# A change to a kernel

A Trainium2 kernel in Tile. Each change is traced through the code before it is run; then its result is given, and at the end why.

## The inputs

From the reference program:

~~~python
D_MODEL = 2048
BATCH = 1
SEQ = 512
DEPTH = 1
HEAD_DIM = 128
CONV_WIDTH = D_MODEL // 2
CONV_GROUPS = CONV_WIDTH // HEAD_DIM
DIL_PAIRS = ((128, 1), (512, 4), (2048, 16))
N_DIL = len(DIL_PAIRS)
HEADS_PER_DIL = (D_MODEL // 2) // HEAD_DIM
N_PAT_HEADS = N_DIL * HEADS_PER_DIL
ATTN_OUT_WIDTH = HEADS_PER_DIL * HEAD_DIM
MIX_WIDTH = CONV_WIDTH + ATTN_OUT_WIDTH
QKV_WIDTH = N_PAT_HEADS * HEAD_DIM
PROJ_WIDTH = 3 * CONV_WIDTH + 3 * QKV_WIDTH
SPLITS = [CONV_WIDTH, 2 * CONV_WIDTH, 3 * CONV_WIDTH,
          3 * CONV_WIDTH + QKV_WIDTH, 3 * CONV_WIDTH + 2 * QKV_WIDTH]
D_FF = 256 * (-(-(8 * D_MODEL) // (3 * 256)))
N_BUCKETS = 32
MAX_DISTANCE = 2048
BLK = 128
LN_EPS = 1e-5
ALPHA = (2 * DEPTH) ** 0.25
BETA = (8 * DEPTH) ** -0.25
kernel_name = "hybrid_conv_dilated_attn_deepnorm_layer"
_drawn_inputs = setup_inputs
def setup_inputs(seed: int = 0) -> dict:
    key = jax.random.key(seed)
    ks = jax.random.split(key, 13)
    f32 = jnp.float32
    col_scale = jnp.concatenate([
        jnp.full((CONV_WIDTH,), BETA, f32),
        jnp.ones((2 * CONV_WIDTH + 2 * QKV_WIDTH,), f32),
        jnp.full((QKV_WIDTH,), BETA, f32)])
    return {
        "x": jax.random.normal(ks[0], (BATCH, SEQ, D_MODEL), f32),
        "w_in": jax.random.normal(ks[1], (DEPTH, D_MODEL, PROJ_WIDTH), f32) * (D_MODEL ** -0.5) * col_scale,
        "conv_mix_w": jax.random.normal(ks[2], (DEPTH, 3, CONV_WIDTH), f32) * (3 ** -0.5),
        "w_out": jax.random.normal(ks[3], (DEPTH, MIX_WIDTH, D_MODEL), f32) * (MIX_WIDTH ** -0.5) * BETA,
        "ln1_g": 1.0 + 0.02 * jax.random.normal(ks[4], (DEPTH, D_MODEL), f32),
        "ln1_b": 0.02 * jax.random.normal(ks[5], (DEPTH, D_MODEL), f32),
        "w_up": jax.random.normal(ks[6], (DEPTH, D_MODEL, 2 * D_FF), f32) * (D_MODEL ** -0.5) * BETA,
        "ffn_conv_w": jax.random.normal(ks[7], (DEPTH, 3, 2 * D_FF), f32) * (3 ** -0.5),
        "ffn_conv_b": 0.02 * jax.random.normal(ks[8], (DEPTH, 2 * D_FF), f32),
        "w_down": jax.random.normal(ks[9], (DEPTH, D_FF, D_MODEL), f32) * (D_FF ** -0.5) * BETA,
        "ln2_g": 1.0 + 0.02 * jax.random.normal(ks[10], (DEPTH, D_MODEL), f32),
        "ln2_b": 0.02 * jax.random.normal(ks[11], (DEPTH, D_MODEL), f32),
        "rel_bias": 0.2 * jax.random.normal(ks[12], (N_BUCKETS, N_PAT_HEADS), f32),
    }
def setup_inputs(seed=0):
    import zlib
    import numpy as np
    out = dict(_drawn_inputs(seed))
    spreads = {}
    factors = {'ln1_g': 7.775,
     'ln1_b': 7.433,
     'ffn_conv_b': 8.0,
     'ln2_g': 8.202,
     'ln2_b': 8.328,
     'rel_bias': 8.0}
    for name, (base, spread) in spreads.items():
        noise = np.random.default_rng([zlib.crc32(name.encode()), seed]).standard_normal(out[name].shape)
        drawn = base * np.exp(spread * noise) if base else spread * noise
        out[name] = __import__('jax').numpy.asarray(drawn.astype(out[name].dtype))
    for name, factor in factors.items():
        out[name] = (out[name] * factor).astype(out[name].dtype)
    return out
~~~

## The kernel

This version passes the check below.

~~~python
import functools
import math
from contextlib import ExitStack
import numpy as np
import concourse.bass as bass
import concourse.tile as tile
from concourse import mybir
from concourse.masks import make_identity
from concourse._compat import with_exitstack
F32 = mybir.dt.float32
F32R = mybir.dt.float32r
AF = mybir.ActivationFunctionType
OP = mybir.AluOpType
AX = mybir.AxisListType
P = 128
D = 2048
S = 512
KT = D // P
NH = 8
NCONV = 8
DFF = 5632
FT = DFF // P
ALPHA = 2.0 ** 0.25
EPS = 1e-5
QSCALE = P ** -0.5
NEG = -3.0e38
BLK = 2048
LA, LB = 383, 255
LTOT = LA + 2 * LB
def _pairs():
    out = []
    for j in range(0, NCONV, 2):
        out += [("u", j, 0), ("c", j, 0), ("b", j, 0)]
    for h in range(0, NH, 2):
        for g in range(3):
            out += [("q", h, g), ("k", h, g), ("v", h, g)]
    return out
def _tile_col(kind, a, g):
    if kind in "ubc":
        return {"u": 0, "b": 8, "c": 16}[kind] + a
    return 24 + {"q": 0, "k": 24, "v": 48}[kind] + g * NH + a
PAIRS = _pairs()
NP1 = len(PAIRS)
UNIT = 1024
NWARM = 6
XS, XL, XF, XR = 4, (0, 0, 1, 4), (1, 2, 3, 6), (7, 9, 11, 12)
HF, HR = 3, (6, 8, 10, 12)
RING = 4
RAWS = 3
PRE1, PRE3 = (1, 5), (1, 5)
PROD = {1: ("A11", "B11", "x1"), 5: ("S1", "T1", "x3"), 6: ("S2", "T2", "x1"), 3: ("S4", "B22", "x3"),
        7: ("S3", "T3", "x1"), 4: ("A22", "T4", "x4"), 2: ("A12", "B21", "x2"),
        "a": ("A11", "B11", "x2"), "b": ("A12", "B21", "x2"), "c": ("A11", "B12", "x3"), "d": ("A12", "B22", "x3"),
        "e": ("S3", "B11", "x4"), "g": ("A22", "B21", "x4"), "f": ("S3", "B12", "x1"), "h": ("A22", "B22", "x1")}
SNAP = {1: ("m", 0), 5: ("m", 1), 7: ("n", 0), 6: ("n", 1)}
MAIN = [1, 5, 6, 3, 7, 4, 2]
LAST = [1, 5, 2, 6, 3, 7, 4]
PLAIN = ["bg", "dh", "e", "f"]
def _plain(seq):
    return isinstance(seq[0], str)
def _banks(q):
    return {"m" if PROD[i][2] in ("x1", "x2") else "n" for i in (q if isinstance(q, str) else [q])}
class Chunks:
    def __init__(self, tiles, j):
        self.tiles, self.j = tiles, j
    def __getitem__(self, at):
        k = at[1]
        if isinstance(k, slice):
            return self.tiles[k.start // 2][:, self.j]
        return self.tiles[k // 2][:, self.j, k % 2]
@with_exitstack
def layer_kernel(ctx: ExitStack, tc: tile.TileContext, xT, x, w_in, w_out, w_up, w_down, cw, fw, lnp, lnc, table,
                 onehot, mask, out):
    nc = tc.nc
    ctx.enter_context(tc.manual_schedule())
    mm = nc.tensor.matmul
    const = ctx.enter_context(tc.tile_pool(name="const", bufs=1))
    wpool = ctx.enter_context(tc.tile_pool(name="wpool", bufs=RING))
    psum = ctx.enter_context(tc.tile_pool(name="psum", bufs=1, space=bass.MemoryType.PSUM))
    dram = ctx.enter_context(tc.tile_pool(name="dram", bufs=1, space=bass.MemoryType.DRAM))
    uid = [0]
    def nm(s):
        uid[0] += 1
        return f"{s}_{uid[0]}"
    def mkpool(stack, name, side="left"):
        return stack.enter_context(tc.tile_pool(name=name, bufs=1, reuse_waits="tile", side=side))
    def bank(i):
        return psum.tile([P, 512], F32, tag=f"bk{i}", name=nm(f"bk{i}"))
    free_banks = list(range(8))
    def get_bank():
        i = free_banks.pop(0)
        return i, bank(i)
    qkv_d = dram.tile([NH, P, 9, S], F32, name="qkv_d")
    yc_d = dram.tile([P, NCONV, S], F32, name="yc_d")
    part_d = dram.tile([4, P, 4, 512], F32, name="part_d")
    n_d = dram.tile([4, P, D], F32, name="n_d")
    act_d = dram.tile([P, FT, S], F32, name="act_d")
    seq_d = dram.tile([3, NH, P, 384], F32, name="seq_d")
    stA_d = dram.tile([NH, S, 2], F32, name="stA_d")
    stB_d = dram.tile([NH, S, 2], F32, name="stB_d")
    ident = const.tile([P, P], F32, name="ident")
    cw_t = const.tile([P, NCONV, 3], F32, name="cw_t")
    fw_t = const.tile([P, 2 * FT, 4], F32, name="fw_t")
    gb_t = const.tile([P, KT, 2], F32, name="gb_t")
    raws, ops, extra = [], [], {}
    st = {"load": 0, "front": 0, "back": 0, "used": 0, "ringed": 0, "freed": 0}
    class Raw:
        def __init__(self, src, cols):
            self.src, self.cols, self.left, self.tile = src, cols, 0, None
            raws.append(self)
    def load_ok():
        n = st["load"]
        return n < len(raws) and (n < RAWS or raws[n - RAWS].left == 0)
    def load_next():
        r = raws[st["load"]]
        r.tile = wpool.tile([P, 2 * UNIT], F32, tag="raw", name=nm("raw"), bufs=RAWS)
        nc.sync.dma_start(r.tile[:, :r.cols], r.src)
        st["load"] += 1
    def tt_tile():
        return wpool.tile([P, UNIT], F32, tag="tt", name=nm("tt"), bufs=3)
    class Op:
        def __init__(self, kind, parts, box=None, ext=0):
            self.kind, self.parts, self.box, self.ext = kind, parts, box, ext
            for r, _ in parts:
                r.left += 1
            ops.append(self)
        def view(self, i):
            r, o = self.parts[i]
            while r.tile is None:
                assert load_ok()
                load_next()
            return r.tile[:, o:o + UNIT]
        def front(self):
            v = [self.view(i) for i in range(len(self.parts))]
            if self.kind[0] == "T":
                self.src = tt_tile()
                prev = v[1] if len(v) > 1 else self.box["T1" if self.kind == "T2" else "T2"]
                nc.vector.tensor_sub(self.src, v[0], prev)
                self.box[self.kind] = self.src
            else:
                self.src = v[0]
            if self.ext:
                self.hi = extra[self.ext].tile([P, UNIT], F32R, name=nm("ehi"))
                self.lo = extra[self.ext].tile([P, UNIT], F32R, name=nm("elo"))
            else:
                self.hi = wpool.tile([P, UNIT], F32R, tag="whi", name=nm("whi"), bufs=RING)
                self.lo = wpool.tile([P, UNIT], F32R, tag="wlo", name=nm("wlo"), bufs=RING)
            nc.scalar.activation(self.hi, self.src, AF.Copy)
        def back(self):
            nc.vector.tensor_sub(self.lo, self.src, self.hi.bitcast(F32))
            for r, _ in self.parts:
                r.left -= 1
    def back_upto(n):
        while st["back"] < n:
            ops[st["back"]].back()
            st["back"] += 1
    def pump(upto=None):
        while upto is None or st["front"] < upto:
            while load_ok():
                load_next()
            i = st["front"]
            if i >= len(ops):
                return
            op = ops[i]
            if (op.ext not in extra) if op.ext else (st["ringed"] - st["freed"] >= RING):
                return
            op.front()
            st["front"] += 1
            if not op.ext:
                st["ringed"] += 1
            back_upto(st["front"] - 1)
    def take():
        i = st["used"]
        if st["front"] <= i:
            pump()
        assert st["front"] > i
        back_upto(i + 1)
        st["used"] += 1
        return ops[i]
    def free(op):
        if not op.ext:
            st["freed"] += 1
        pump()
    def wino_ops(src, p, seq):
        if set(seq) <= {1, 2}:
            for q in seq:
                Op("B", [(Raw(src[p, q - 1][:, :UNIT], UNIT), 0)])
            return
        if _plain(seq):
            rows = {}
            for q in seq:
                i, j = int(PROD[q[0]][1][1]) - 1, int(PROD[q[0]][1][2]) - 1
                if i not in rows:
                    rows[i] = Raw(src[p, i], 2 * UNIT)
                Op("B", [(rows[i], j * UNIT)])
            return
        ra, rb = Raw(src[p, 0], 2 * UNIT), Raw(src[p, 1], 2 * UNIT)
        b11, b12, b21, b22 = (ra, 0), (ra, UNIT), (rb, 0), (rb, UNIT)
        parts = {"B11": [b11], "B21": [b21], "B22": [b22], "T1": [b12, b11], "T2": [b22], "T3": [b12, b22],
                 "T4": [b21]}
        box = {}
        for q in seq:
            k = PROD[q][1]
            Op(k, parts[k], box)
    def tm_ops(src, ext=0):
        r = Raw(src, 2 * UNIT)
        for i in range(2):
            Op("W", [(r, i * UNIT)], None, ext)
    def plan(n, nplain, npre):
        pl, wi = range(nplain), range(nplain, nplain + npre)
        seqs = [(p, [1], True) for p in wi] + [(p, ["a", "c"], True) for p in pl] + [(p, [2], True) for p in wi]
        seqs += [(p, PLAIN, False) for p in pl]
        for p in range(nplain, n):
            seqs.append((p, [q for q in (LAST if p == n - 1 else MAIN) if p >= nplain + npre or q > 2], False))
        return seqs
    plan1, plan3 = plan(NP1, *PRE1), plan(FT, *PRE3)
    for p, seq, _ in plan1:
        wino_ops(w_in, p, seq)
    for c in range(4):
        tm_ops(w_out[0, c])
        tm_ops(w_out[1, c])
    for c in range(4):
        tm_ops(w_out[2, c])
    for c in range(4):
        tm_ops(w_out[3, c], 1 if c < 2 else 0)
    for p, seq, _ in plan3:
        wino_ops(w_up, p, seq)
    NQ = FT // 4
    for q in range(NQ):
        for c in range(4):
            tm_ops(w_down[q, c], 2 if q == NQ - 1 and c < 2 else 0)
    def split(hi, lo, src):
        nc.scalar.activation(hi, src, AF.Copy)
        nc.vector.tensor_sub(lo, src, hi.bitcast(F32))
    pending = []
    def later(n, fn):
        pending.append([n, fn])
    def tick(n=1):
        for e in pending:
            e[0] -= n
        due = [e for e in pending if e[0] <= 0]
        pending[:] = [e for e in pending if e[0] > 0]
        for e in due:
            e[1]()
    def flush():
        while pending:
            tick(100)
    pairb = {}
    def region(p, name):
        rg = pairb.setdefault(p, {})
        b = "m" if name in ("x1", "x2") else "n"
        if b not in rg:
            rg[b + "i"], rg[b] = get_bank()
        return rg[b][:, 256:] if name in ("x1", "x3") else rg[b][:, :256]
    def product(p, q, X, last):
        op = take()
        for q in q if isinstance(q, str) else [q]:
            xn, _, reg = PROD[q]
            xh, xl = X[xn]
            first = not _banks(q) & set(pairb.get(p, {}))
            ps = region(p, reg)
            for k in range(8):
                w = slice(k * P, (k + 1) * P)
                mm(ps, op.hi[:, w], xh[:, k], start=first and k == 0, stop=False, skip_group_check=True)
                mm(ps, op.hi[:, w], xl[:, k], start=False, stop=False, skip_group_check=True)
                mm(ps, op.lo[:, w], xh[:, k], start=False, stop=last and k == 7, skip_group_check=True)
        return op
    kept = {}
    def run_pre(pl, X, keep, hook):
        pre = [(p, q) for p, seq, early in pl if early for q in seq]
        for i, (p, q) in enumerate(pre):
            free(product(p, q, X, False))
            if i == len(pre) - 4:
                for r in sorted({p for p, q in pre if q == "a"}):
                    kept[r] = keep()
                    for j, reg in enumerate(("x2", "x3")):
                        nc.scalar.activation(kept[r][:, j], region(r, reg), AF.Copy)
            hook()
    def run_plain(pl, X, otile, done, hook):
        def finish(p):
            o = otile()
            for i, reg in ((0, "x2"), (2, "x3")):
                nc.scalar.activation(o[:, i], region(p, reg), AF.Copy)
            for i, j, reg in ((1, 0, "x4"), (3, 1, "x1")):
                nc.vector.tensor_add(o[:, i], region(p, reg), kept[p][:, j])
            free_banks.extend((pairb[p]["ni"], pairb[p]["mi"]))
            del pairb[p]
            done(p, o)
        for p, seq, pre in pl:
            if pre or not _plain(seq):
                continue
            for i, q in enumerate(seq):
                op = product(p, q, X, not _banks(q) & set().union(*map(_banks, seq[i + 1:])))
                if i == len(seq) - 1:
                    later(2, functools.partial(finish, p))
                free(op)
                tick()
                hook()
    def run_pairs(pl, X, stile, otile, bands, done, hook=None):
        for p, seq, pre in pl:
            if pre or _plain(seq):
                continue
            sn = {b: stile(b).rearrange("p (a t) -> p a t", a=2) for b in "mn"}
            def snap(q):
                b, i = SNAP[q]
                nc.scalar.activation(sn[b][:, i], region(p, PROD[q][2]), AF.Copy)
            if 1 not in seq:
                snap(1)
            box = {"todo": 2}
            def combine(p, b, sn, box):
                if "o" not in box:
                    box["o"] = otile()
                bands(p, box["o"], b, pairb[p][b], sn[b])
                free_banks.append(pairb[p][b + "i"])
                box["todo"] -= 1
                if box["todo"] == 0:
                    del pairb[p]
                    done(p, box["o"])
            sent = set()
            for i, q in enumerate(seq):
                left = set(seq[i + 1:])
                op = product(p, q, X, not _banks(q) & set().union(*map(_banks, left)))
                if q in SNAP:
                    snap(q)
                for b, need in (("m", {7, 2, 5}), ("n", {3, 4, 6, 7})):
                    if b not in sent and not need & left:
                        sent.add(b)
                        later(2, functools.partial(combine, p, b, sn, box))
                free(op)
                tick()
                if hook:
                    hook(p, q)
    def schedule(at):
        n = [0]
        def hook():
            for fn in at.get(n[0], []):
                fn()
            n[0] += 1
        return hook
    def tm_unit(banks, Y, k0, ts, first, last, op):
        for i in range(2):
            yh, yl = Y[k0 + i]
            w = slice(i * 512, (i + 1) * 512)
            for n, t in enumerate(ts):
                tt = slice(t * P, (t + 1) * P)
                mm(banks[n], yh[:, tt], op.hi[:, w], start=first and i == 0, stop=False)
                mm(banks[n], yh[:, tt], op.lo[:, w], start=False, stop=False)
                mm(banks[n], yl[:, tt], op.hi[:, w], start=False, stop=last and i == 1)
    def tm_use(banks, Y, k0, first, last):
        op = take()
        tm_unit(banks, Y, k0, range(4), first, last, op)
        free(op)
    def put(X, name, ks, src):
        nc.scalar.activation(X[name][0][:, ks], src, AF.Copy)
    def low(X, name, ks, src):
        nc.vector.tensor_sub(X[name][1][:, ks], src, X[name][0][:, ks].bitcast(F32))
    def s_raw(pool, n):
        return [pool.tile([P, 2, 2, 256], F32, tag=f"{n}_{i}", name=nm(n)) for i in range(4)]
    def s_alloc(X, pools):
        for n in ("S2", "S4"):
            tiles = [None] * 4
            X[n] = (Chunks(tiles, 0), Chunks(tiles, 1))
        X["pools"] = pools
    def s_first(X, raw, k):
        ks = slice(k, k + 2)
        a11, a21, a22 = raw["S2"][k // 2][:, 0], raw["S4"][k // 2][:, 0], raw["S4"][k // 2][:, 1]
        s3 = tt_tile().rearrange("p (s t) -> p s t", t=256)[:, :2]
        put(X, "A22", ks, a22)
        nc.vector.tensor_sub(s3, a21, a11)
        put(X, "S3", ks, s3)
        low(X, "A22", ks, a22)
        low(X, "S3", ks, s3)
    def s_rest(X, raw, k):
        ks = slice(k, k + 2)
        (a11, a12), (a21, a22) = ([raw[n][k // 2][:, j] for j in range(2)] for n in ("S2", "S4"))
        v = tt_tile().rearrange("p (s t) -> p s t", t=256)
        w = tt_tile().rearrange("p (s t) -> p s t", t=256)
        s1, s2, s4 = v[:, :2], v[:, 2:], w[:, :2]
        nc.vector.tensor_add(s1, a21, a22)
        put(X, "S1", ks, s1)
        nc.vector.tensor_sub(s2, s1, a11)
        nc.vector.tensor_sub(s4, a12, s2)
        for n in ("S2", "S4"):
            X[n][0].tiles[k // 2] = X["pools"][n].tile([P, 2, 2, 256], F32R, tag=f"{n}_{k // 2}", name=nm(n))
        put(X, "S2", ks, s2)
        put(X, "S4", ks, s4)
        low(X, "S1", ks, s1)
        low(X, "S2", ks, s2)
        low(X, "S4", ks, s4)
    def xtile(pool, n):
        return tuple(pool.tile([P, 8, 256], F32R, tag=n + s, name=nm(n + s)) for s in "hl")
    ph1 = ExitStack()
    xp = mkpool(ph1, "xp")
    X = {n: xtile(xp, n) for n in ("A11", "A12", "S1")}
    raw = {n: s_raw(xp, n) for n in ("S2", "S4")}
    X.update((n, xtile(xp, n)) for n in ("S3", "A22"))
    s_alloc(X, {"S2": xp, "S4": xp})
    tps = ExitStack()
    tp = mkpool(tps, "tp1", "right")
    def x_load(i, k):
        nc.sync.dma_start(raw["S2"][k // 2][:, i], xT[:, i, k:k + 2])
    def x_split(i, k):
        n = ("A11", "A12")[i]
        split(X[n][0][:, k:k + 2], X[n][1][:, k:k + 2], raw["S2"][k // 2][:, i])
    wt = tt_tile()[:, :256 + P]
    nc.vector.memset(wt, 0.0)
    nc.scalar.activation(ident[:, 0:1], wt[:, 0:1], AF.Copy)
    i, b = get_bank()
    for _ in range(NWARM):
        mm(b[:, :256], wt[:, :P], wt[:, P:], start=True, stop=True)
    free_banks.insert(0, i)
    def x2_load(i):
        nc.sync.dma_start(raw["S4"][i], xT[:, 2:4, 2 * i:2 * i + 2])
    x_load(0, 0)
    load_next()
    for k in range(2, 8, 2):
        x_load(0, k)
    load_next()
    load_next()
    x2_load(0)
    x_split(0, 0)
    pump(1)
    back_upto(1)
    for k in range(2, 8, 2):
        x_split(0, k)
    pump()
    todo = {}
    def plan_work(i, fn, *args):
        todo.setdefault(i, []).append(functools.partial(fn, *args))
    for i in range(1, 4):
        plan_work(XL[i], x2_load, i)
    for i in range(4):
        plan_work(2 + i // 2, x_load, 1, 2 * i)
        plan_work(XS + i // 2, x_split, 1, 2 * i)
        plan_work(XF[i], s_first, X, raw, 2 * i)
        plan_work(XR[i], s_rest, X, raw, 2 * i)
    hook = schedule(todo)
    def keep1():
        return tp.tile([P, 2, 256], F32, tag="kp", name=nm("kp"), bufs=PRE1[0])
    run_pre(plan1, X, keep1, hook)
    make_identity(nc, ident)
    nc.sync.dma_start(cw_t, cw)
    nc.sync.dma_start(fw_t, fw)
    nc.sync.dma_start(gb_t, lnc)
    def stile1(b):
        return tp.tile([P, 512], F32, tag="s" + b, name=nm("s" + b), bufs=2)
    def otile1():
        return tp.tile([P, 4, 256], F32, tag="o", name=nm("o"), bufs=3)
    def bias_setup(g=0):
        if g == 0:
            held["tb"] = tp.tile([32, 3 * NH], F32, name="tb")
            nc.gpsimd.dma_start(held["tb"], table)
        a, b = [0, LA, LA + LB, LTOT][g:g + 2]
        v = otile1().rearrange("p a b -> p (a b)")
        oh, mk = v[:32, 0:b - a], v[:NH, 512:512 + b - a]
        nc.gpsimd.dma_start(oh, onehot[:, a:b])
        nc.gpsimd.dma_start(mk, mask[:, a:b])
        def finish():
            i, ps = get_bank()
            mm(ps[:NH, :b - a], held["tb"][:, g * NH:(g + 1) * NH], oh, start=True, stop=True)
            nc.vector.tensor_add(mk, ps[:NH, :b - a], mk)
            free_banks.append(i)
            nc.gpsimd.dma_start(seq_d[g, :, :, :b - a], mk[:, None].to_broadcast([NH, P, b - a]))
            if g < 2:
                later(2, lambda: bias_setup(g + 1))
        later(4, finish)
    def bands(p, o, b, ps, sn):
        dst = o[:, 0::3] if b == "m" else o[:, 1:3]
        nc.vector.tensor_add(dst, ps.rearrange("p (a t) -> p a t", a=2), sn)
    def bands1(p, o, b, ps, sn):
        if PAIRS[p][2] == 0:
            return bands(p, o, b, ps, sn)
        ov = o.rearrange("p a t -> p (a t)").rearrange("p (f r m) -> p f r m", f=2, r=4)
        for i in range(2):
            f, h = (i, i) if b == "m" else (i, 1 - i)
            nc.vector.tensor_add(ov[:, f, :, 64 * h:64 * h + 64],
                                 ps[:, 256 * i:256 * i + 256].rearrange("p (m r) -> p r m", r=4),
                                 sn[:, i].rearrange("p (m r) -> p r m", r=4))
    held = {}
    def taps(dst, src, w):
        for sh in (1, 2):
            nc.vector.scalar_tensor_tensor(dst[:, sh:], src[:, :S - sh], w[:, 2 - sh:3 - sh], dst[:, sh:],
                                           op0=OP.mult, op1=OP.add)
    def done1(p, o):
        kind, a, g = PAIRS[p]
        o = o.rearrange("p (f h) t -> p f (h t)", f=2)
        if kind == "u":
            held["u"] = o
        elif kind == "c":
            nc.vector.tensor_mul(o, o, held["u"])
            cc = held["u"]
            for f in range(2):
                nc.scalar.activation(cc[:, f], o[:, f], AF.Copy, scale=cw_t[:, a + f, 2:3])
                later(1 + f, functools.partial(taps, cc[:, f], o[:, f], cw_t[:, a + f]))
            held["c"] = cc
        elif kind == "b":
            nc.vector.tensor_mul(o, o, held["c"])
            nc.gpsimd.dma_start(yc_d[:, a:a + 2], o)
            if a == NCONV - 2:
                bias_setup()
        else:
            slot = 6 + g if kind == "v" else 2 * g + (kind == "k")
            nc.gpsimd.dma_start(qkv_d[a:a + 2, :, slot, :].rearrange("h p t -> p h t"), o)
    run_plain(plan1, X, otile1, done1, hook)
    run_pairs(plan1, X, stile1, otile1, bands1, done1)
    ph1.close()
    ybs, yas, ycs, ats = ExitStack(), ExitStack(), ExitStack(), ExitStack()
    at = mkpool(ats, "at")
    H = {}
    def a_load(h, eng):
        d = H[h] = {}
        d["qk"] = at.tile([P, 6, S], F32, tag="qk", name=nm("qk"), bufs=2)
        d["ba"] = at.tile([P, 384], F32, tag="ba", name=nm("ba"))
        d["bb"] = at.tile([P, 256], F32, tag="bb", name=nm("bb"))
        eng.dma_start(d["qk"], qkv_d[h, :, 0:6, :])
        def toep(g, off, n):
            s = seq_d[g, h]
            return bass.AP(tensor=s.tensor, offset=s.offset + off, ap=[[383, P], [1, n]])
        eng.dma_start(d["ba"][:, 0:P], toep(0, 255, P))
        eng.dma_start(d["ba"][:, P:], toep(0, 127, 256))
        eng.dma_start(d["bb"][:, :P], toep(1, 127, P))
        eng.dma_start(d["bb"][:, P:], toep(2, 127, P))
    def a_loadv(h, eng):
        H[h]["v"] = at.tile([P, 3, S], F32, tag="v", name=nm("v"))
        eng.dma_start(H[h]["v"], qkv_d[h, :, 6:9, :])
    def yc_load(q):
        r = at.tile([P, 4, S], F32, tag="pt", name=nm("ycr"))
        (nc.sync if q else nc.gpsimd).dma_start(r, yc_d[:, 4 * q:4 * q + 4])
        return r
    a_load(0, nc.gpsimd)
    ycr = [yc_load(0)]
    flush()
    tps.close()
    yap = mkpool(yas, "yap", "right")
    ya = [yap.tile([P, 2, S], F32R, tag=f"S2_{i}", name=nm("ya")) for i in range(4)]
    ybp = mkpool(ybs, "ybp", "right")
    yb = ybp.tile([P, 2, 4, S], F32R, name="yb")
    ycp = mkpool(ycs, "ycp", "right")
    yc = [ycp.tile([P, 4, S], F32R, name=nm("yc")) for _ in range(4)]
    Y = []
    for hi, lo in ((yc[0], yc[1]), (yc[2], yc[3])):
        Y += [(hi[:, i], lo[:, i]) for i in range(4)]
    Y += [(ya[i][:, 0], ya[i][:, 1]) for i in range(4)] + [(yb[:, 0, i], yb[:, 1, i]) for i in range(4)]
    def a_scores(h):
        d = H[h]
        qk, ba, bb = d["qk"], d["ba"], d["bb"]
        SA = d["SA"] = at.tile([P, 4, 256], F32, tag="SA", name=nm("SA"), bufs=2)
        SB = d["SB"] = at.tile([P, 4, 256], F32, tag="SB", name=nm("SB"), bufs=2)
        sx = d["st"] = at.tile([P, 2, 8, 2], F32, tag="st", name=nm("st"), bufs=2)
        for pr in range(2):
            ps = bank(4 + pr)
            for i in range(2):
                n = 2 * pr + i
                lo = 0 if n else P
                mm(ps[:, i * 256 + lo:(i + 1) * 256], qk[:, 0, n * P:(n + 1) * P],
                   qk[:, 1, (n - 1) * P + lo:(n + 1) * P], start=True, stop=True)
            if pr == 0:
                nc.vector.scalar_tensor_tensor(SA[:, 0:2].rearrange("p a b -> p (a b)")[:, P:], ps[:, P:], QSCALE,
                                               ba, op0=OP.mult, op1=OP.add)
            else:
                nc.vector.scalar_tensor_tensor(
                    SA[:, 2:4], ps.rearrange("p (a b) -> p a b", a=2), QSCALE,
                    ba[:, None, P:].to_broadcast([P, 2, 256]), op0=OP.mult, op1=OP.add)
        for pr in range(2):
            ps = bank(6 + pr)
            for i in range(2):
                r = 2 * pr + i
                rs = slice(r * P, (r + 1) * P)
                for g in range(2):
                    o = i * 256 + g * P
                    mm(ps[:, o:o + P], qk[:, 2 + 2 * g, rs], qk[:, 3 + 2 * g, rs], start=True, stop=True)
            nc.vector.scalar_tensor_tensor(
                SB[:, 2 * pr:2 * pr + 2], ps.rearrange("p (a b) -> p a b", a=2), QSCALE,
                bb[:, None, :].to_broadcast([P, 2, 256]), op0=OP.mult, op1=OP.add)
        nc.vector.tensor_reduce(sx[:, 0, 0:1, 0], SA[:, 0, P:], axis=AX.X, op=OP.max, negate=True)
        nc.vector.tensor_reduce(sx[:, 0, 1:4, 0], SA[:, 1:], axis=AX.X, op=OP.max, negate=True)
        nc.vector.tensor_reduce(sx[:, 0, 4:8, 0], SB, axis=AX.X, op=OP.max, negate=True)
        for n in range(4):
            lo = 0 if n else P
            nc.scalar.activation(SA[:, n, lo:], SA[:, n, lo:], AF.Exp, bias=sx[:, 0, n, 0:1],
                                 accum_out=sx[:, 0, n, 1:2])
        for n in range(4):
            nc.scalar.activation(SB[:, n], SB[:, n], AF.Exp, bias=sx[:, 0, 4 + n, 0:1],
                                 accum_out=sx[:, 0, 4 + n, 1:2])
        with nc.allow_non_contiguous_dma(reason="softmax statistics"):
            nc.gpsimd.dma_start(stA_d[h].rearrange("(n i) s -> i n s", n=4), sx[:, 0, 0:4, :])
            nc.gpsimd.dma_start(stB_d[h].rearrange("(m r) s -> m r s", r=4), sx[:, 0, 4:8, :])
            nc.gpsimd.dma_start(sx[:, 1, 0:4, :], stB_d[h].rearrange("(n i) s -> i n s", n=4))
            nc.gpsimd.dma_start(sx[:, 1, 4:8, :], stA_d[h].rearrange("(m r) s -> m r s", r=4))
    def a_norm(h):
        d = H[h]
        sx = d["st"]
        w = at.tile([P, 8, 8], F32, tag="sw", name=nm("sw"), bufs=2)
        nmx, dd, ez, zz, f = w[:, 0], w[:, 1:3], w[:, 3:5], w[:, 5], w[:, 6]
        nc.vector.tensor_tensor(nmx, sx[:, 0, :, 0], sx[:, 1, :, 0], op=OP.min)
        for i in range(2):
            nc.vector.tensor_sub(dd[:, i], nmx, sx[:, i, :, 0])
        nc.scalar.activation(dd, dd, AF.Exp)
        nc.vector.tensor_mul(ez, dd, sx[:, :, :, 1])
        nc.vector.tensor_add(zz, ez[:, 0], ez[:, 1])
        nc.vector.reciprocal(zz, zz)
        nc.vector.tensor_mul(f, dd[:, 0], zz)
        for n in range(4):
            lo = 0 if n else P
            nc.vector.tensor_scalar(d["SA"][:, n, lo:], d["SA"][:, n, lo:], f[:, n:n + 1], None, op0=OP.mult)
        for n in range(4):
            nc.vector.tensor_scalar(d["SB"][:, n], d["SB"][:, n], f[:, 4 + n:5 + n], None, op0=OP.mult)
    def a_tr(h):
        d = H[h]
        pt = d["pt"] = at.tile([P, 16, P], F32, tag="pt", name=nm("pt"))
        vt = d["vt"] = at.tile([P, 12, P], F32, tag="vt", name=nm("vt"))
        for g in range(3):
            ps = bank(4 + g)
            for i in range(4):
                nc.tensor.transpose(ps[:, i * P:(i + 1) * P], d["v"][:, g, i * P:(i + 1) * P], ident)
            nc.scalar.activation(vt[:, 4 * g:4 * g + 4].rearrange("p a b -> p (a b)"), ps, AF.Copy)
        for q in range(4):
            ps = bank(4 + (3 + q) % 4)
            src = d["SA"] if q < 2 else d["SB"]
            lo = P if q == 0 else 0
            for i in range(lo // P, 4):
                n, s = 2 * (q % 2) + i // 2, (i % 2) * P
                nc.tensor.transpose(ps[:, i * P:(i + 1) * P], src[:, n, s:s + P], ident)
            dst = pt[:, 4 * q:4 * q + 4].rearrange("p a b -> p (a b)")
            if q % 2 == 0:
                nc.scalar.activation(dst[:, lo:], ps[:, lo:], AF.Copy)
            else:
                nc.vector.tensor_copy(dst, ps)
    def a_pv(h):
        d = H[h]
        pt, vt = d["pt"], d["vt"]
        pa, pb = bank(4), bank(5)
        for n in range(4):
            o = slice(n * P, (n + 1) * P)
            if n:
                mm(pa[:, o], vt[:, n - 1], pt[:, 2 * n], start=True, stop=False)
            mm(pa[:, o], vt[:, n], pt[:, 2 * n + 1], start=(n == 0), stop=True)
        for r in range(4):
            o = slice(r * P, (r + 1) * P)
            mm(pb[:, o], vt[:, 4 + r], pt[:, 8 + 2 * r], start=True, stop=False)
            mm(pb[:, o], vt[:, 8 + r], pt[:, 9 + 2 * r], start=False, stop=True)
        sa = at.tile([P, S], F32, tag="sa", name=nm("sa"))
        nc.scalar.activation(sa, pa, AF.Copy)
        nc.vector.tensor_add(sa.rearrange("p (m r) -> p m r", r=4), pb.rearrange("p (r m) -> p m r", r=4),
                             sa.rearrange("p (m r) -> p m r", r=4))
        split(Y[NCONV + h][0], Y[NCONV + h][1], sa)
    xv = x.rearrange("(t p) d -> t p d", p=P)
    fl = {"n": 0, "banks": None}
    def fill():
        n = fl["n"]
        c, u = divmod(n, 4)
        fl["n"] += 1
        if u == 0:
            fl["banks"] = [bank(t) for t in range(4)]
        banks = fl["banks"]
        if n >= 16:
            tm_use(banks, Y, NCONV + 2 * u, u == 0, u == 1)
            return
        if u == 0:
            for t in range(4):
                fl[t] = at.tile([P, 512], F32, tag="xc", name=nm("xc"), bufs=4)
                nc.gpsimd.dma_start(fl[t], xv[t, :, c * 512:(c + 1) * 512])
        tm_use(banks, Y, 2 * u, u == 0, u == 3)
    def partial_out():
        n = fl["n"]
        if n % 4 or n > 16:
            return
        for t in range(4):
            nc.vector.scalar_tensor_tensor(fl[t], fl[t], ALPHA, fl["banks"][t], op0=OP.mult, op1=OP.add)
            nc.gpsimd.dma_start(part_d[t, :, n // 4 - 1], fl[t])
    def yc_split(q):
        for i in range(2):
            ks = slice(2 * i, 2 * i + 2)
            split(yc[2 * q][:, ks], yc[2 * q + 1][:, ks], ycr[q][:, ks])
    yc_split(0)
    for s in range(NH + 2):
        if s < NH:
            a_scores(s)
        if s + 1 < NH:
            a_load(s + 1, nc.sync)
        if s == 0:
            ycr.append(yc_load(1))
        if s < NH or s > NH:
            fill()
        if 0 < s <= NH:
            a_norm(s - 1)
        if s > 1:
            a_pv(s - 2)
        if s <= NH:
            fill()
        if s == 0:
            yc_split(1)
        if 0 < s <= NH:
            a_tr(s - 1)
            if s % 2:
                partial_out()
        if s < NH:
            a_loadv(s, nc.sync)
    banks = fl["banks"]
    ats.close()
    ycs.close()
    a1s, chs, zas, zbs, exs = (ExitStack() for _ in range(5))
    a1p = mkpool(a1s, "a1p")
    A1h = a1p.tile([P, 2, 8, 256], F32R, tag="h", name="A1h")
    A1l = a1p.tile([P, 2, 8, 256], F32R, tag="l", name="A1l")
    chp = mkpool(chs, "chp")
    zbp = mkpool(zbs, "zbp")
    zap = mkpool(zas, "zap")
    def otile3():
        return chp.tile([P, 4, 256], F32, tag="o", name=nm("o"), bufs=2)
    def keep3():
        return stile3().rearrange("p (a t) -> p a t", a=2)
    def stile3(b=None):
        return zbp.tile([P, 512], F32, tag="z", name=nm("z"), bufs=8)
    def ztile(t):
        return stile3() if t >= 2 else zap.tile([P, 512], F32, tag="z", name=nm("z"), bufs=8)
    z = [[ztile(t) for c in range(4)] for t in range(4)]
    for c in range(4):
        for t in range(4):
            nc.gpsimd.dma_start(z[t][c], part_d[t, :, c])
    extra[1] = mkpool(exs, "ex1", "right")
    bst = const.tile([P, 4, 4, 6], F32, name="bst")
    lst = const.tile([P, 4, 8], F32, name="lst")
    eps_t = lst[:, 0, 7:8]
    nc.vector.memset(eps_t, EPS)
    def ln_stats(t, fill=()):
        w = lst[:, t]
        v, sd, r, a = w[:, 2:3], w[:, 3:4], w[:, 4:5], w[:, 5:6]
        steps = [lambda: nc.vector.reciprocal(r, sd),
                 lambda: nc.vector.scalar_tensor_tensor(a, r, v, r, op0=OP.mult, op1=OP.mult),
                 lambda: nc.vector.tensor_scalar(a, a, -0.5, 1.5, op0=OP.mult, op1=OP.add),
                 lambda: nc.vector.tensor_mul(r, r, a)]
        nc.vector.bn_aggr(w[:, 0:2], bst[:, t])
        nc.scalar.activation(sd, w[:, 1:2], AF.Sqrt, bias=eps_t)
        nc.vector.tensor_scalar(v, w[:, 1:2], EPS, None, op0=OP.add)
        for i, step in enumerate(steps):
            if fill:
                fill[i]()
            step()
    def ln_norm(t):
        w = lst[:, t]
        nc.vector.scalar_tensor_tensor(w[:, 6:7], w[:, 0:1], -1.0, w[:, 4:5], op0=OP.mult, op1=OP.mult)
        for c in (0, 2, 1, 3):
            nc.scalar.activation(z[t][c], z[t][c], AF.Identity, bias=w[:, 6:7], scale=w[:, 4:5])
    free_banks[:] = [4, 5, 6, 7]
    def z_add(t, c, ps, stats):
        nc.vector.tensor_add(z[t][c], z[t][c], ps)
        if stats:
            nc.vector.bn_stats(bst[:, t, c], z[t][c])
    ids = [0, 1, 2, 3]
    for c in range(4):
        if c:
            got = [get_bank() for _ in range(4)]
            ids, banks = [i for i, _ in got], [b for _, b in got]
            tm_use(banks, Y, NCONV, True, False)
            tm_use(banks, Y, NCONV + 2, False, True)
        for t in range(4):
            z_add(t, c, banks[t], False)
        free_banks.extend(ids)
    def tail_group(Yq, mid, done, late):
        us = [take() for _ in range(8)]
        for t in range(4):
            for j, c in enumerate((2, 3, 0, 1) if t == 3 else range(4)):
                i, b = get_bank()
                for q in range(2):
                    tm_unit([b], Yq, 2 * q, [t], q == 0, q == 1, us[2 * c + q])
                nc.vector.tensor_add(z[t][c], z[t][c], b)
                free_banks.append(i)
                mid(t, j, 0)
                nc.vector.bn_stats(bst[:, t, c], z[t][c])
                mid(t, j, 1)
                if t == 3:
                    for q in range(2):
                        free(us[2 * c + q])
                    if j == 0 and late:
                        done(2)
            if t != 2 or not late:
                done(t)
    def tr_k(k, half, dst):
        i, ps = get_bank()
        for a in range(2):
            for u in range(2):
                kk = k + 8 * a
                nc.tensor.transpose(ps[:, (2 * a + u) * P:(2 * a + u + 1) * P],
                                    z[2 * half + u][kk // 4][:, kk % 4 * P:(kk % 4 + 1) * P], ident)
        for a in range(2):
            kk = k + 8 * a
            nc.scalar.activation(dst[k // 2][:, a, k % 2], ps[:, a * 256:(a + 1) * 256], AF.Identity,
                                 bias=gb_t[:, kk, 1:2], scale=gb_t[:, kk, 0:1])
        free_banks.append(i)
    def ln1(t):
        ln_stats(t)
        ln_norm(t)
        for c in range(4):
            nc.gpsimd.dma_start(n_d[t, :, c * 512:(c + 1) * 512], z[t][c])
    raw = {"S2": s_raw(yap, "S2")}
    def half1(t, c, when):
        n = 4 * t + c - 8
        if when == 0 or not 0 <= n < 4:
            return
        for k in (2 * n, 2 * n + 1):
            tr_k(k, 0, raw["S2"])
        ks = slice(2 * n, 2 * n + 2)
        split(A1h[:, :, ks], A1l[:, :, ks], raw["S2"][n])
    tail_group(Y[12:], half1, ln1, True)
    exs.close()
    ybs.close()
    zas.close()
    xrs = ExitStack()
    xrp = mkpool(xrs, "xrp", "right")
    raw["S4"] = s_raw(xrp, "S4")
    X = {n: xtile(xrp, n) for n in ("A22", "S1")}
    s_alloc(X, {"S2": yap, "S4": xrp})
    s3p = mkpool(zas, "s3p")
    X["S3"] = xtile(s3p, "S3")
    X["A11"], X["A12"] = (A1h[:, 0], A1l[:, 0]), (A1h[:, 1], A1l[:, 1])
    todo = {}
    for i in range(4):
        plan_work(HF + 2 * i, tr_k, 2 * i, 1, raw["S4"])
        plan_work(HF + 2 * i + 1, tr_k, 2 * i + 1, 1, raw["S4"])
        plan_work(HF + 2 * i + 1, s_first, X, raw, 2 * i)
        plan_work(HR[i], s_rest, X, raw, 2 * i)
    hook = schedule(todo)
    run_pre(plan3, X, keep3, hook)
    YG, act = {}, {}
    def act_load(q, pool, tag, eng):
        act[q] = pool.tile([P, 4, S], F32, tag=tag, name=nm("ar"))
        eng.dma_start(act[q], act_d[:, 4 * q:4 * q + 4, :])
    def act_split(q, ah, al):
        for i in range(2):
            ks = slice(2 * i, 2 * i + 2)
            split(ah[:, ks], al[:, ks], act[q][:, ks])
        YG[q] = [(ah[:, i], al[:, i]) for i in range(4)]
    def act_first(p, q):
        if p < FT - 1:
            return
        if q == 2:
            act_load(0, xrp, "S1h", nc.gpsimd)
            act_load(1, xrp, "S1l", nc.gpsimd)
            for s in "hl":
                act[s] = a1p.tile([P, 2, 4, S], F32R, tag=s, name=nm("A" + s))
        if q in (6, 3):
            n = (6, 3).index(q)
            act_split(n, act["h"][:, n], act["l"][:, n])
    def done3(j, o):
        o = o.rearrange("p (f h) t -> p f (h t)", f=2)
        cv = [stile3() for _ in range(2)]
        for f in range(2):
            ft = j + f * FT
            nc.scalar.activation(cv[f], o[:, f], AF.Identity, bias=fw_t[:, ft, 3:4], scale=fw_t[:, ft, 2:3])
        def gate():
            taps(cv[1], o[:, 1], fw_t[:, j + FT])
            nc.scalar.activation(cv[1], cv[1], AF.Silu)
        def mul():
            nc.vector.tensor_mul(cv[0], cv[0], cv[1])
            nc.gpsimd.dma_start(act_d[:, j, :], cv[0])
        later(1, gate)
        later(2, lambda: taps(cv[0], o[:, 0], fw_t[:, j]))
        later(3, mul)
    run_plain(plan3, X, otile3, done3, hook)
    run_pairs(plan3, X, stile3, otile3, bands, done3, act_first)
    xrs.close()
    yas.close()
    ds, es, gs = ExitStack(), ExitStack(), ExitStack()
    zp = mkpool(ds, "zp", "right")
    z = [[zp.tile([P, 512], F32, name=nm("zz")) for c in range(4)] for t in range(4)]
    ids = {}
    def down_unit(q, c):
        got = [get_bank() for _ in range(4)]
        for i in range(2):
            tm_use([b for _, b in got], YG[q], 2 * i, i == 0, i == 1)
            tick()
        for t in range(4):
            if q == 0:
                nc.scalar.activation(z[t][c], got[t][1], AF.Copy)
            else:
                z_add(t, c, got[t][1], False)
            free_banks.append(got[t][0])
    down_unit(0, 0)
    flush()
    zas.close()
    zbs.close()
    chs.close()
    dp = mkpool(ds, "dp")
    act["ah2"] = dp.tile([P, 4, S], F32R, name="ah2")
    act["al2"] = dp.tile([P, 4, S], F32R, name="al2")
    gp = mkpool(ds, "gp")
    np_ = mkpool(gs, "np")
    gb = {}
    def load_gb(r):
        for i in range(2):
            gb[i] = gp.tile([P, D], F32, tag=f"gb{i}", name=nm("gb"))
            nc.sync.dma_start(gb[i], lnp[r + i:r + i + 1, :].to_broadcast([P, D]))
    def residual(t, c):
        cs = slice(c * 512, (c + 1) * 512)
        r = np_.tile([P, 512], F32, tag="n", name=nm("n"), bufs=4)
        nc.gpsimd.dma_start(r, n_d[t, :, cs])
        def add():
            nc.vector.tensor_mul(r, r, gb[0][:, cs])
            nc.vector.tensor_add(r, r, gb[1][:, cs])
            nc.vector.scalar_tensor_tensor(z[t][c], r, ALPHA, z[t][c], op0=OP.mult, op1=OP.add)
        later(3, add)
    for q in range(NQ - 1):
        for c in range(4):
            if q + c == 0:
                continue
            down_unit(q, c)
            if c == 1 and q + 2 < NQ:
                if q == 0:
                    load_gb(0)
                b = (q + 2) % 3
                act_load(q + 2, dp, "ar", nc.sync)
                if b == 2:
                    act_split(q + 2, act["ah2"], act["al2"])
                else:
                    act_split(q + 2, act["h"][:, b], act["l"][:, b])
            if 1 <= q <= 4:
                residual(q - 1, c)
        if q == 5:
            flush()
            gs.close()
            extra[2] = mkpool(es, "ex2")
            load_gb(2)
    ov = out.rearrange("(t p) d -> t p d", p=P)
    def affine(t, c, i):
        cs = slice(c * 512, (c + 1) * 512)
        w = lst[:, t]
        if i == 0:
            nc.vector.scalar_tensor_tensor(z[t][c], z[t][c], w[:, 0:1], gb[0][:, cs], op0=OP.subtract, op1=OP.mult)
        else:
            nc.vector.scalar_tensor_tensor(z[t][c], z[t][c], w[:, 4:5], gb[1][:, cs], op0=OP.mult, op1=OP.add)
            nc.sync.dma_start(ov[t, :, cs], z[t][c])
    def between(t, j, when):
        if 0 < t < 3:
            affine(t - 1, j, when)
    def ln2(t):
        if t < 2:
            return ln_stats(t)
        ln_stats(t, [functools.partial(affine, t, c, 0) for c in range(4)])
        for c in range(4):
            affine(t, c, 1)
    tail_group(YG[NQ - 1], between, ln2, False)
    es.close()
    ds.close()
    a1s.close()
N_BUCKETS = 32
MAX_DISTANCE = 2048
def _bucket(dist):
    max_exact = N_BUCKETS // 2
    n = np.maximum(dist, 1).astype(np.float32)
    large = max_exact + (np.log(n / max_exact) / math.log(MAX_DISTANCE / max_exact)
                         * (N_BUCKETS - max_exact)).astype(np.int32)
    large = np.minimum(large, N_BUCKETS - 1)
    return np.where(dist < max_exact, dist, large).astype(np.int32)
def _bias_constants():
    oh = np.zeros((N_BUCKETS, LTOT), np.float32)
    mk = np.zeros((NH, LTOT), np.float32)
    offs = [0, LA, LA + LB]
    for g in range(3):
        n = LA if g == 0 else LB
        steps = (255 if g == 0 else 127) - np.arange(n)
        if g == 0:
            ok, dist = (steps >= 0) & (steps <= 128), steps
        elif g == 1:
            ok, dist = steps >= 0, 4 * steps
        else:
            ok, dist = (steps >= 0) & (steps % 4 == 0), 4 * steps
        bk = _bucket(np.maximum(dist, 0))
        for j in range(n):
            if ok[j]:
                oh[bk[j], offs[g] + j] = 1.0
            else:
                mk[:, offs[g] + j] = NEG
    return oh, mk
_INS = ["xT", "x", "w_in", "w_out", "w_up", "w_down", "cw", "fw", "lnp", "lnc", "table", "onehot", "mask"]
def kernel(x, w_in, conv_mix_w, w_out, ln1_g, ln1_b, w_up, ffn_conv_w, ffn_conv_b, w_down, ln2_g, ln2_b, rel_bias):
    import concourse.bacc as bacc
    from concourse.bass_utils import run_bass_kernel_spmd
    c = np.ascontiguousarray
    a = {}
    x2 = np.asarray(x)[0]
    a["x"] = c(x2)
    a["xT"] = c(x2.T.reshape(2, 8, P, 2, 256).transpose(2, 3, 0, 1, 4).reshape(P, 4, 8, 256))
    wi = np.asarray(w_in)[0].reshape(2, 8, P, 96, P)
    cols = np.array([_tile_col(k, h + f, g) for k, h, g in PAIRS for f in range(2)])
    wi = wi[:, :, :, cols, :].reshape(2, 8, P, 48, 2, P)
    a["w_in"] = c(wi.transpose(3, 0, 2, 4, 1, 5).reshape(48, 2, P, BLK))
    wo = np.asarray(w_out)[0].reshape(4, 4, P, 4, 512)
    a["w_out"] = c(wo.transpose(0, 3, 2, 1, 4).reshape(4, 4, P, BLK))
    wu = np.asarray(w_up)[0].reshape(2, 8, P, 2, FT, P)
    a["w_up"] = c(wu.transpose(4, 0, 2, 3, 1, 5).reshape(FT, 2, P, BLK))
    wd = np.asarray(w_down)[0].reshape(11, 4, P, 4, 512)
    a["w_down"] = c(wd.transpose(0, 3, 2, 1, 4).reshape(11, 4, P, BLK))
    a["cw"] = c(np.asarray(conv_mix_w)[0].reshape(3, NCONV, P).transpose(2, 1, 0))
    fwb = np.concatenate([np.asarray(ffn_conv_w)[0], np.asarray(ffn_conv_b)], axis=0)
    a["fw"] = c(fwb.reshape(4, 2 * FT, P).transpose(2, 1, 0))
    a["lnp"] = c(np.concatenate([np.asarray(v) for v in (ln1_g, ln1_b, ln2_g, ln2_b)], axis=0))
    lc = np.concatenate([np.asarray(ln1_g), np.asarray(ln1_b)], axis=0)
    a["lnc"] = c(lc.reshape(2, KT, P).transpose(2, 1, 0))
    a["table"] = c(np.asarray(rel_bias))
    a["onehot"], a["mask"] = _bias_constants()
    nc = bacc.Bacc("TRN2", target_bir_lowering=False, num_devices=1)
    arrays, args = {}, []
    for name in _INS:
        v = a[name]
        arrays[f"in_{name}_dram"] = v
        args.append(nc.dram_tensor(f"in_{name}_dram", v.shape, mybir.dt.from_np(v.dtype), kind="ExternalInput").ap())
    args.append(nc.dram_tensor("out_0_dram", (S, D), F32, kind="ExternalOutput").ap())
    with tile.TileContext(nc) as tc:
        layer_kernel(tc, *args)
    r = run_bass_kernel_spmd(nc, [arrays], core_ids=[0])
    return r.results[0]["out_0_dram"].reshape(1, S, D)
~~~

## The check

Each version is built for the chip and then run in the instruction-level simulator with its race detector on. The run must end, and the outputs must be finite and agree with the reference within bounds. A version can fail by a data race, a semaphore race, a deadlock, NaN or inf, wrong values, a read of memory that it has not written, or a refusal by the build. The simulator fills memory that was never written with NaN and refuses most reads of bytes that still belong to an earlier tile. Tile gives a tile its slot at its first write; tiles of one tag take their slots in the order in which the code first writes them, while other ready work may be reordered; a deadlock over slots is found when the kernel is built. The race detector takes semaphore waits and drains, with what follows from them, as order. Queue order serves between TensorE's matmuls and transposes, except in the row-tile case below; on another engine it does not order a compute instruction's write after an earlier compute instruction's read, whatever the distance. It also counts as data races, when nothing orders them, two engines on one PSUM bank and 32-partition quadrant, reads included; two matmuls from different row tiles of one tiling mode into one bank and quadrant; and two Pool instructions in which different Q7 cores both read or both write the same 16 partitions, the cores being counted from each operand's start partition. A wait on an engine's compute instruction covers its earlier compute instructions. Most reads of SBUF or PSUM bytes last written under another tensor's name are refused, padding included.

## Change 1, to the kernel above

~~~diff
--- before.py
+++ after.py
@@ -47,7 +47,7 @@
 HF, HR = 3, (6, 8, 10, 12)
 RING = 4
 RAWS = 3
-PRE1, PRE3 = (1, 5), (1, 5)
+PRE1, PRE3 = (2, 4), (1, 5)
 PROD = {1: ("A11", "B11", "x1"), 5: ("S1", "T1", "x3"), 6: ("S2", "T2", "x1"), 3: ("S4", "B22", "x3"),
         7: ("S3", "T3", "x1"), 4: ("A22", "T4", "x4"), 2: ("A12", "B21", "x2"),
         "a": ("A11", "B11", "x2"), "b": ("A12", "B21", "x2"), "c": ("A11", "B12", "x3"), "d": ("A12", "B22", "x3"),
~~~

### Trace

1. The diff has one hunk: `PRE1` goes from (1, 5) to (2, 4); `PRE3` keeps its values. It reaches `plan(NP1, *PRE1)` (product and op order in phase 1), the PSUM banks from `get_bank`, and `bufs=PRE1[0]` of tag "kp" in `tp`, now 2 slots.

2. Plan by hand: `pl` = 0, 1 and `wi` = 2..5. The early products are (2,1) (3,1) (4,1) (5,1) (0,a) (0,c) (1,a) (1,c) (2,2) (3,2) (4,2) (5,2): twelve, as 5+2+5 was. PLAIN for p=0 and p=1 follows (8 products, formerly 4), then p=2..5 run [5,6,3,7,4], p=6..46 run MAIN, and p=47 runs LAST. `wino_ops` is called in that same order, so `take()` meets the matching op.

3. Do the banks run out? Product 1 opens "m" for p=2..5: 4 banks. "a" opens "m" and "c" opens "n" for p=0 and 1: 4 more. Product 2 (x2) reuses "m". That makes 8 of 8, with bank 0 returned by `free_banks.insert(0, i)`. PLAIN of p=0 and p=1 opens nothing. The next new bank is "n" of p=2, for product 5. `later(2, functools.partial(finish, p))` for p=0 is queued before the tick of its last product, so it fires at the tick after p=1's "bg" and extends `free_banks` by two. Product 5 of p=2 therefore finds two banks. finish(1) fires at the tick after that product, returning two more. p=2's m combine fires after product 4, its n combine after p=3's first product. `pop(0)` never meets an empty list here.

4. Accumulation bits: "a" and "c" start "m" and "n", and `first` is false for b, g, d, h, e, f. Fresh halves x4 and x1 have clear bits and are overwritten first, as the Trainium skill's PSUM page states for columns not written since the clear. Product 2 likewise writes a clear x2 after product 1. p=1 is in separate banks.

5. Is the snapshot too early? `if i == len(pre) - 4` is i=8; (1,c) is at i=7. Both kept tiles hold only a and c, and b comes at index 12. The copies read the banks of p=0 and 1, while the next matmul goes to p=3's bank. Tile orders the later PE writes after these reads.

6. Operand readiness: A12 is split at hooks 4 and 5; its first use is product 2 at i=8. A22 and S3 finish at hook 6, with first use at index 12. The last `s_rest` is hook 12, in p=0's PLAIN; S1, S2 and S4 are used only from index 20 on. Hook 12 still occurs, since `run_plain` calls it 8 times.

7. Could tt slots (3) jam? The first T op is now index 20. With ring 4 it is fronted after 17 frees, that is after product 16, while `s_rest` took its last tt tiles at hook 12. Thus the T chain and the `s_rest` tiles do not interleave. Raw loads: each `raws[n - RAWS]` has its ops at least two ops back, and `back_upto(st["front"] - 1)` has closed them; at p=2, `ra` waits on p=0's row 0 and `rb` on p=1's row 1, both finished by then.

8. Values for p=1: PAIRS[1] is ("c",0,0), so natural layout is wanted. `finish` gives o0 = a+b, o1 = e+g+a, o2 = c+d, o3 = f+h+c, that is C11, C21, C12, C22, matching feature block then token half. With g=0 no permutation is skipped. done1(0) sets `held["u"]` before done1(1) multiplies by it; taps finish two ticks on, well before p=2's "b". Three "o" slots cover u, c, b.

9. Space, bytes per partition in phase 1. const: 512+96+1408+128+384+128 = 2656. wpool: 24576+12288+32768 = 69632. xp: 5×16384 + 32768 = 114688. tp1: kp 4096 + s 8192 + o 12288 + tb 96 = 24672. The sum is 211648, against about 208 KiB usable by the skill's SBUF page: about 1,200 spare. In the next phase `at` opens after xp closes, so the larger tp1 has ample room.

10. PRE3's phase is untouched; `keep3` does not use PRE1. All phase-1 banks are returned by ticks or `flush()`.

11. Nothing found fails. The riskiest new access is p=2's "n" bank with all 8 banks taken, closed by `free_banks.extend((pairb[p]["ni"], pairb[p]["mi"]))` in finish(0), a tick inside p=1. Remaining doubt is the margin of about 1,200 bytes. The forecast is a pass.

Verdict before the run: it passes the check (chance of passing: 88 in 100).

### Result

The version passed the check.

## Why change 1 passed

A near version read memory that it had not written, or went out of bounds:

~~~text
RuntimeError: Attempt to read data for sbuf tensor A22h_1641_13295 (id: 1396) accessed memory that's potentially conflicting with
  - elo_1575_12744 (line 144, id: 1362)
~~~

From that version to this one:

~~~diff
--- before.py
+++ after.py
@@ -48,5 +48,5 @@
 RING = 4
 RAWS = 3
-PRE1, PRE3 = (1, 4), (1, 4)
+PRE1, PRE3 = (2, 4), (1, 5)
 PROD = {1: ("A11", "B11", "x1"), 5: ("S1", "T1", "x3"), 6: ("S2", "T2", "x1"), 3: ("S4", "B22", "x3"),
         7: ("S3", "T3", "x1"), 4: ("A22", "T4", "x4"), 2: ("A12", "B21", "x2"),
~~~

The place easiest to break is the count of early products against the fixed hook numbers. `hook()` runs after each product, so a chunk prepared at hook n is ready only for products of index n+1 and later.

In phase 3, `plan_work(HF + 2 * i + 1, s_first, X, raw, 2 * i)` with `HF` = 3 puts the last A22 chunk (i = 3) at hook 10. The first product to read A22 is "g" in "bg". `PRE3` = (1, 5) gives 5+2+5 = 12 early products, so "bg" has index 12. The near version's (1, 4) gives 4+2+4 = 10, so "bg" has index 10 and reads k = 6 and 7 before hook 10 writes them.

The message fits: A22h of `xrp` still holds bytes of an `elo` tile, likely from `ex1`, also on the right side and closed before `xrp` opens.

In phase 1, (2, 4) gives 4+4+4 = 12 early products, and `XF` ends at hook 6, before "bg" at index 12. Even (1, 4) there would put "bg" at 10, after hook 6. The two returned banks of `finish(0)` arrive before p=2 needs its "n" bank.

The deciding rule, that most reads of bytes last written under another tensor's name are refused, comes from the check and the message.

On a chip. No chip run of this version is shown, and a pass in the simulator leaves that open.

The trace in hindsight. The forecast was right. Step 6 decided it for phase 1: A12 by hook 5 against index 8, A22 by hook 6 against index 12, `s_rest` by hook 12 against index 20. Step 3's bank order and step 7's slot order also recount correctly. Step 9's sum recounts to 211648, and the pass settles step 11's doubt about the margin of about 1,200 bytes. Step 10 dismissed phase 3 because `PRE3` is unchanged, which is true, but did not count hook 10 against "bg" there, the spot where the near version broke.

To carry over. When a change alters how many products run before a phase's main sequence, recount each operand's first-reading product index against the fixed hook number that writes its last chunk, since a hook runs after the product of the same index.
